# A change to a kernel

A Trainium2 kernel in raw Bass. Each change is traced through the code before it is run; then its result is given, and at the end why.

## The inputs

From the reference program:

~~~python
D_MODEL = 2048
BATCH = 1
SEQ = 256
DEPTH = 1
DEC_BATCH = 8
DEC_SEQ = 1
PAST_LEN = 2048
PAGE_SIZE = 128
S5_WIDTH = D_MODEL // 2
S5_GROUP = 16
S5_GROUPS = S5_WIDTH // S5_GROUP
S5_STATE = 64
HG_WIDTH = D_MODEL // 2
HG_HEAD_DIM = 128
HG_HEADS = HG_WIDTH // HG_HEAD_DIM
HG_CHUNK = 64
SPLIT_SIZES = (S5_WIDTH, HG_WIDTH, HG_WIDTH, HG_WIDTH, HG_WIDTH, D_MODEL, D_MODEL)
IN_COLS = sum(SPLIT_SIZES)
SPLIT_POINTS = tuple(np.cumsum(SPLIT_SIZES)[:-1].tolist())
N_GROUPS = 4
EXPERTS_PER_GROUP = 8
N_EXPERTS = N_GROUPS * EXPERTS_PER_GROUP
TOP_K = 2
D_EXPERT = 256
PLE_DIM = 256
DEEPNORM_ALPHA = (2 * DEPTH) ** 0.25
DEEPNORM_BETA = (8 * DEPTH) ** -0.25
LN_EPS = 1e-5
RMS_EPS = 1e-6
DT_MIN = 1e-3
DT_MAX = 1e-1
kernel_name = "s5_hgrn2_gated_parallel_hiermoe_decoder_step"
F32 = jnp.float32
~~~

The reference program's inputs, by name, type and shape:

~~~text
x_prompt: float32 [1, 256, 2048]
x_sample: float32 [8, 1, 2048]
p_prompt: float32 [1, 1, 256, 256]
p_sample: float32 [1, 8, 1, 256]
state_s5_re: float32 [1, 8, 64, 64]
state_s5_im: float32 [1, 8, 64, 64]
state_hgrn: float32 [1, 8, 8, 128, 128]
w_in: float32 [1, 2048, 9216]
s5_lambda_re: float32 [1, 64, 64]
s5_lambda_im: float32 [1, 64, 64]
s5_log_dt: float32 [1, 64]
s5_b_re: float32 [1, 64, 64, 16]
s5_b_im: float32 [1, 64, 64, 16]
s5_c_re: float32 [1, 64, 16, 64]
s5_c_im: float32 [1, 64, 16, 64]
s5_d: float32 [1, 1024]
s5_w_glu: float32 [1, 1024, 1024]
hg_lower_bounds: float32 [1, 1024]
hg_norm_gain: float32 [1, 128]
w_branch_a: float32 [1, 1024, 2048]
w_branch_b: float32 [1, 1024, 2048]
w_out: float32 [1, 2048, 2048]
ln1_gain: float32 [1, 2048]
ln1_bias: float32 [1, 2048]
w_group_router: float32 [1, 2048, 4]
b_group_router: float32 [1, 4]
w_expert_router: float32 [1, 2048, 32]
b_expert_router: float32 [1, 32]
w_exp_gate: float32 [1, 32, 2048, 256]
w_exp_up: float32 [1, 32, 2048, 256]
w_exp_down: float32 [1, 32, 256, 2048]
w_ple_proj: float32 [1, 256, 2048]
w_ple_gate: float32 [1, 2048, 2048]
ln2_gain: float32 [1, 2048]
ln2_bias: float32 [1, 2048]
~~~

## The kernel

This version passes the check below. Parts that the changes do not touch are left out, as marked.

~~~python
from contextlib import ExitStack
import numpy as np
import concourse.bass as bass
from concourse import mybir
F32 = mybir.dt.float32
F32R = mybir.dt.float32r
I32 = mybir.dt.int32
U32 = mybir.dt.uint32
ALU = mybir.AluOpType
ACT = mybir.ActivationFunctionType
AX_X = mybir.AxisListType.X
P = 128
D = 2048
KD = D // P
T = 256
NB = 8
NT = T + NB
HALF = 128
W = 1024
KW = W // P
NST = 32
HEADS = 8
HG = 4
GROUPS, EPG, FE = 4, 8, 256
NEXP = GROUPS * EPG
RM = 10
FILLERS = (40, 12)
FIXED = 8
WIDE = 12
PAIRS = [[2 * g, 2 * g + 1] for g in range(NEXP // 2)]
# ... lines 31 to 40 stand in the diff
NORM_ORDER = (2, 0, 1)
LEVELS = [1, 2, 4, 8, 16, 32, 64]
C_ID, C_LT, C_IO, C_MJ, C_MC, C_MB, C_CS = 0, 128, 256, 384, 388, 390, 392
C_RS = 408
C_MASK = C_RS + 512
C_END = C_MASK + 8 * 128
def shape_constants():
    r = np.arange(128)
    c = np.zeros((128, C_END), np.float32)
    c[:, C_ID:C_ID + 128] = np.eye(128)
    c[:, C_LT:C_LT + 128] = r[:, None] < r[None, :]
    c[:, C_IO:C_IO + 128] = r[None, :]
    c[:, C_MJ:C_MJ + 4] = (r[:, None] // 32) == np.arange(4)
    c[:, C_MC:C_MC + 2] = ((r[:, None] // 16) % 2) == np.arange(2)
    c[:, C_MB:C_MB + 2] = (r[:, None] // 64) == np.arange(2)
    for h in range(HG):
        c[:, C_CS + h * HG + h] = 1.0 / 128
        c[h, C_RS + h * 128:C_RS + (h + 1) * 128] = 1.0
    c[:, C_MASK:C_MASK + 128] = np.eye(128)
    for n, w in enumerate(LEVELS):
        s, t = r[:, None], r[None, :]
        c[:, C_MASK + (n + 1) * 128:C_MASK + (n + 2) * 128] = (
            (s // (2 * w) == t // (2 * w)) & (s // w % 2 == 0) & (t // w % 2 == 1))
    return c
RD = 4
RH = 2
BLK_IN, BLK_GLU, BLK_BB, BLK_BA, BLK_O, BLK_END = 0, 18, 20, 24, 28, 32
N_IN, N_GLU, N_BB, N_BA, N_O, N_END = 0, 72, 76, 84, 92, 108
SPLIT_IN = 8
def is_split(n):
# ... lines 71 to 73 left out
def build(nc, t, outs):
    base = (nc.sbuf_base + 63) // 64 * 64
    end = nc.sbuf_usable_end
    R_CONST = base
# ... lines 78 to 81 left out
    R_RAW = R_GAB + 2 * KD * NT * 4
    R_HI = R_RAW + RD * 8192
    R_AR = R_HI + RH * 8192
    assert R_AR + 59520 <= end
    used_const = [R_CONST]
    def at(name, off, shape, dt=F32):
        return nc.alloc_sbuf_tensor_at(name, shape, dt, offset=off)
    def const(name, shape, dt=F32):
        size = 4
        for s in shape[1:]:
            size *= s
        off = used_const[0]
        used_const[0] = off + (size + 31) // 32 * 32
        assert used_const[0] <= R_XT, name
        return at(name, off, shape, dt)
    ident = const("ident", [P, 128])
    lowtri = const("lowtri", [P, 128])
    iota = const("iota", [P, 128])
    ones = const("ones", [P, 128])
    small = const("small", [P, 24])
    maskJ, maskC, maskB = small[:, 0:4], small[:, 4:6], small[:, 6:8]
    colsel = small[:, 8:24].rearrange("p (h m) -> p h m", h=HG)
    rowsel_at = used_const[0]
    rowsel = const("rowsel", [HG, HG, 128])
    masks_at = used_const[0]
    masks = const("masks", [P, 8, 128])
    dskip = const("dskip", [P, KW])
    gnorm = const("gnorm", [P, 1])
    lbraw = const("lbraw", [P, KW])
    lb = const("lb", [P, KW])
# ... lines 112 to 118 stand in the diff
    ab = const("ab", [P, 2, NST])
    mag = const("mag", [P, NST])
    stats = const("stats", [P, 3, 4, 6])
    mv = const("mv", [P, 3, 2])
    rstd = const("rstd", [P, 3])
    nmr = const("nmr", [P, 3])
    XT = at("XT", R_XT, [P, KD, NT])
    U = at("U", R_Z, [P, KW, NT])
    Q = at("Q", R_Z + ZSZ, [P, KW, NT])
    FG = at("FG", R_Z + 2 * ZSZ, [P, KW, NT])
    IV = at("IV", R_Z + 3 * ZSZ, [P, KW, NT])
    G = at("G", R_Z + 4 * ZSZ, [P, KW, NT])
    GA = at("GA", R_GAB, [P, KD, NT])
    GB = at("GB", R_GAB + KD * NT * 4, [P, KD, NT])
    XH = at("XH", R_GAB, [P, KD, NT], F32R)
    XL = at("XL", R_GAB + KD * NT * 4, [P, KD, NT], F32R)
    raw = at("raw", R_RAW, [P, RD, 2048])
    lo = at("lo", R_RAW, [P, RD, 2048], F32R)
    hi = at("hi", R_HI, [P, RH, 2048], F32R)
    xtok = at("xtok", R_AR, [P, 3, D])
    Pr = at("Pr", R_AR, [P, NST, HALF])
    Pi = at("Pi", R_AR + 16384, [P, NST, HALF])
    BBT = at("BBT", R_AR + 32768, [P, 2, KW, 128])
    CT = at("CT", R_AR + 40960, [P, 2, KW, 128])
    wA = at("wA", R_AR + 49152, [P, 2, T])
    wB = at("wB", R_AR + 51200, [P, 2, T])
    ws = at("ws", R_AR + 53248, [P, 2, T])
    xst = at("xst", R_AR + 55296, [P, 2, 2, T])
    o = R_Z + 3 * ZSZ
# ... lines 148 to 184 left out
    YGL = at("YGL", R_AR + ZSZ, [P, KW, NT], F32R)
    YAH = at("YAH", R_AR + 2 * ZSZ, [P, KW, NT], F32R)
    YAL = at("YAL", R_AR + 3 * ZSZ, [P, KW, NT], F32R)
    YBH = at("YBH", R_AR + 4 * ZSZ, [P, KW, NT], F32R)
    YBL = at("YBL", R_AR + 5 * ZSZ, [P, KW, NT], F32R)
    MH = at("MH", R_Z + ZSZ, [P, KD, NT], F32R)
    ML = at("ML", R_Z + 3 * ZSZ, [P, KD, NT], F32R)
    htok = at("htok", R_AR, [P, 3, D])
    wrr = at("wrr", R_AR + 40960, [P, KD, 36])
    rbias = at("rbias", R_AR + 47104, [P, 36])
    pT = at("pT", R_AR + 50272, [P, 2, NT])
    ptok = at("ptok", R_AR + 52416, [P, 3, 256])
    HT = at("HT", R_XT, [P, KD, NT])
    plebuf = at("plebuf", sigtmp_at, [P, 4, NT])
    atok = at("atok", R_Z, [P, 3, D])
    hH = at("hH", R_AR + 24576, [P, 2, KD, 128], F32R)
    hL = at("hL", R_AR, [P, 2, KD, 128], F32R)
    hS = at("hS", R_AR + 52384, [P, KD, 128], F32R)
    assert R_AR + 52384 + 8192 <= end
    selm = at("selm", R_AR + 40960, [P, 2, 2, 256], F32R)
    sels = at("sels", R_AR + 45056, [P, 2, 256], F32R)
    SelT = at("SelT", R_AR + 47104, [P, 2, NT], F32R)
    outh = at("outh", R_AR + 16384, [P, 2, 512], F32R)
    outl = at("outl", R_AR + 20480, [P, 2, 512], F32R)
    Xg = at("Xg", R_Z + 24576, [P, KD, 256])
    mslot = [at(f"mslot{n}", off, [P, 2048]) for n, off in enumerate(
        [R_GAB + 8192 * q for q in range(4)] + [R_RAW + 8192 * q for q in range(4)] + [R_HI, R_HI + 8192])]
    gsil = at("gsil", masks_at, [P, FE])
    hid = at("hid", masks_at + 1024, [P, FE])
    hidT = at("hidT", masks_at + 2048, [P, 2, 128])
# ... lines 215 to 220 stand in the diff
    lnrow = at("lnrow", R_AR + 45568, [KD, 2, 128])
    wsum = at("wsum", R_AR + 46720, [P, 2, 36])
    wall = at("wall", R_AR + 47264, [P, 2, 36])
    diag = at("diag", sigtmp_at, [P, 2, NT])
    spread_ln = at("spread_ln", R_AR + 16384, [P, 2, NT])
    small_at = [rowsel_at]
    def router_small(name, shape, dt=F32):
        size = 4
        for x in shape[1:]:
            size *= x
        off = small_at[0]
        small_at[0] = off + (size + 31) // 32 * 32
        assert small_at[0] <= rowsel_at + 2048, name
        return at(name, off, shape, dt)
    logit = router_small("logit", [P, 3, 36])
    lg8 = router_small("lg8", [P, 3, 8])
    gmx = router_small("gmx", [P, 3, 8])
    gix = router_small("gix", [P, 3, 8], U32)
    gif = router_small("gif", [P, 3, 8])
    ing = router_small("ing", [P, 3, 8])
    emx = router_small("emx", [P, 3, 8])
    eix = router_small("eix", [P, 3, 8], U32)
    eif = router_small("eif", [P, 3, 8])
    gex = router_small("gex", [P, 3, 4])
    rsm = router_small("rsm", [P, 3, 8])
    ctmp = router_small("ctmp", [P, 3, 8])
    mem8 = router_small("mem8", [P, 2, 3, EPG])
    o = R_Z
    beats = at("beats", o, [P, NEXP - FIXED, NEXP - FIXED])
    key = at("key", o + 3200, [P, NEXP])
    place = at("place", o + 3328, [P, NEXP])
    whose = at("whose", o + 3456, [P, NEXP])
    total = at("total", o + 3584, [P, NEXP])
    choice = at("choice", o + 3712, [P, 2, 3, NEXP])
    spot = at("spot", o + 4480, [P, 2, 3, NEXP])
    spotid = at("spotid", o + 5248, [P, 2, 3])
    memn = at("memn", o + 5312, [P, 3, NEXP])
    over = at("over", o + 5696, [P, 6])
    inall = at("inall", o + 5728, [P, 3, NEXP])
    ln1 = const("ln1", [P, 2, KD])
    lnk = const("lnk", [P, 2, KD])
    warm = const("warm", [P, 1])
    oh = const("oh", [P, 3, GROUPS])
    mem = const("mem", [P, 3, NEXP])
    comb = const("comb", [P, 3, NEXP])
    rank = const("rank", [P, 3, NEXP])
    flagf = const("flagf", [P, 2])
    flag = const("flag", [P, 1], I32)
    order = const("order", [P, NEXP], I32)
    with ExitStack() as ctx:
        def sem(name):
            return ctx.enter_context(nc.semaphore(name))
        bank = [ctx.enter_context(nc.psum_tensor(f"bank{n}", [P, 512], F32)) for n in range(8)]
        s_const, s_id, s_vec = sem("const_loaded"), sem("identity_loaded"), sem("vectors_loaded")
# ... lines 275 to 280 stand in the diff
        acc_ready = sem("tile_summed")
        acc_read = [sem(f"bank{m}_read") for m in range(4)]
        sig_ready = sem("sigmoid_ready")
        misc_ready = sem("side_bank_ready")
        misc_read = {b: sem(f"side_bank{b}_read") for b in (4, 5, 6, 7)}
        chain = sem("vector_chain")
        xh_done, xt_done = sem("x_high_done"), sem("x_split_done")
        a_hi, a_lo, a_raw = sem("act_high"), sem("act_low"), sem("act_raw")
        s_ones = sem("ones_set")
        lb_diff, lb_exp = sem("lower_bound_diff"), sem("lower_bound_exp")
        dt_exp, dt_wide = sem("dt_exp"), sem("dt_wide")
        ang_ready, trig_done, abs_done = sem("angle_ready"), sem("trig_done"), sem("abs_done")
        tab_part, tab_done = sem("table_products"), sem("table_sums")
        blk_ready, ublk_ready = sem("block_forms_ready"), sem("sample_u_ready")
        bu_ready, bu_read = sem("bu_ready"), sem("bu_read")
        xt_ready, xt_used = sem("s5_x_ready"), sem("s5_x_used")
        yt_ready, gelu_done = sem("y_ready"), sem("gelu_done")
        outT, st_out = sem("states_transposed"), sem("stores_done")
        h_k, h_q, h_sc, h_scread = sem("hg_k_ready"), sem("hg_level_ready"), sem("hg_scores"), sem("hg_scores_read")
        h_kts, h_blk, h_new = sem("hg_k_decayed"), sem("hg_v_spread"), sem("hg_state_new")
        h_stq = [sem("hg_state_in0"), sem("hg_state_in1")]
        h_sto = [sem("hg_state_out0"), sem("hg_state_out1")]
        h_ms, h_sqrt, h_rstd = sem("hg_ms"), sem("hg_sqrt"), sem("hg_rstd")
        h_fin, h_done = sem("hg_final"), sem("hg_done")
        hpre, stat_done = sem("h_pre_ready"), sem("stats_taken")
        ln_var, ln_sq, ln_nmr = sem("variance"), sem("deviation"), sem("ln_scalars")
        gained = sem("gained")
        norm_act = sem("normalized")
        w_gained, diag_ready = sem("router_weights_scaled"), sem("diagonals_ready")
        ht_mul, ht_done = sem("features_normalized"), sem("features_ready")
# ... lines 311 to 352 left out
        misc = {}
# ... lines 354 to 356 left out
        def block_of(rnd, g):
            for blk, groups in enumerate(BLOCKS[rnd]):
                if g in groups:
                    return blk, groups.index(g), g == groups[-1]
# ... lines 361 to 378 left out
        for rnd, plan in enumerate(PLANS):
            for g, experts in enumerate(plan):
                for s in range(4):
# ... lines 382 to 384 left out
                    if rnd == 0 and g in PLE_AT:
                        ple_places(PLE_AT[g], PLE_SLICE.get(s, ()))
# ... lines 387 to 402 left out
        def side_read(eng, name):
            n, b, use = misc[name]
# ... lines 405 to 416 left out
        def _(pe):
            ring = [4, 5, 6, 7]
            def side(name):
# ... lines 420 to 422 left out
                misc[name] = (len(misc), b, uses[b])
# ... lines 424 to 428 left out
            def mm(out, w, x, start, stop):
                return nc.tensor.matmul(out, w, x, start=start, stop=stop)
# ... lines 431 to 435 left out
            for k in range(KD):
# ... lines 437 to 439 left out
                for tt, (t0, tn) in enumerate(TOK):
                    last = nc.tensor.transpose(b[:, t0:t0 + tn], xtok[0:tn, tt, k * 128:(k + 1) * 128],
                                               ident[0:tn, 0:tn])
# ... lines 443 to 486 left out
            def hgrn(hg, p):
                H0 = hg * HG
                if p == 0:
                    for c in range(2):
                        b = side(("v", hg, c))
                        for hh in range(HG):
                            last = nc.tensor.transpose(b[:, hh * 128:(hh + 1) * 128],
                                                       IV[:, H0 + hh, c * 128:(c + 1) * 128], ident[:, :])
                        last.then_inc(misc_ready, 1)
                    pe.wait_ge(h_k, hg + 1)
                    for name, src, h0 in (("sv", IV, H0), ("sk", kk, 0)):
                        b = side((name, hg))
                        for hh in range(HG):
                            last = nc.tensor.transpose(b[0:NB, hh * 128:(hh + 1) * 128],
                                                       src[:, h0 + hh, T:NT], ident[:, :])
# ... lines 502 to 518 left out
                if p == 8:
                    pe.wait_ge(h_kts, hg + 1)
                    for c in range(2):
                        b = side(("k", hg, c))
                        for hh in range(HG):
                            last = nc.tensor.transpose(b[:, hh * 128:(hh + 1) * 128],
                                                       kt[:, 0, hh, c * 128:(c + 1) * 128], ident[:, :])
# ... lines 526 to 570 left out
            for c in range(N_GLU):
                if c == 1:
                    pe.wait_ge(dt_wide, 1)
                    b = side("par")
                    for i in range(3):
                        last = nc.tensor.transpose(b[:, 32 * i:32 * i + 32], parnat[:, i, :],
                                                   ident[0:32, 0:32])
                    last.then_inc(misc_ready, 1)
                if c == 5 or c == 6:
                    pe.wait_ge(blk_ready, c - 4)
                    for ri in range(2):
                        for half in range(2):
                            b = side((c, ri, half))
                            for q in range(4):
                                k = half * 4 + q
                                last = nc.tensor.transpose(
                                    b[:, q * 128:(q + 1) * 128],
                                    yblk[:, ri].rearrange("p t c -> p (t c)")[:, k * 128:(k + 1) * 128],
                                    ident[:, :])
                            last.then_inc(misc_ready, 1)
                if c == 7:
                    b = side("s")
                    for q in range(4):
                        last = nc.tensor.transpose(b[:, q * 128:(q + 1) * 128], snat[:, q // 2, q % 2, :],
                                                   ident[:, :])
# ... lines 596 to 619 left out
                if c == S5_END:
# ... lines 621 to 624 left out
                    for ri in range(2):
                        last = nc.tensor.transpose(b[0:NST, ri * 128:(ri + 1) * 128], fin[:, ri, :],
                                                   ident[:, :])
                    last.then_inc(misc_ready, 1)
                    b = side("xso")
                    for q in range(4):
                        last = nc.tensor.transpose(b[:, q * 128:(q + 1) * 128],
                                                   xs[:, q // 2, (q % 2) * 128:(q % 2 + 1) * 128], ident[:, :])
# ... lines 633 to 665 left out
            for k in range(2):
                for tt, (t0, tn) in enumerate(TOK):
                    last = nc.tensor.transpose(b2[k][:, t0:t0 + tn], ptok[0:tn, tt, k * 128:(k + 1) * 128],
                                               ident[0:tn, 0:tn])
# ... lines 670 to 672 left out
            for i in range(2):
                last = nc.tensor.transpose(b[:, i * KD:(i + 1) * KD], lnrow[:, i, :], ident[0:KD, 0:KD])
# ... lines 675 to 685 left out
            def to_tokens(name, src, ready):
                def go(j):
                    pe.wait_ge(ready, j + 1)
                    for tt, (t0, tn) in enumerate(TOK):
                        b = side((name, j, tt))
                        for q in range(4):
                            last = nc.tensor.transpose(b[0:tn, q * 128:(q + 1) * 128],
                                                       src[:, 4 * j + q, t0:t0 + tn], ident[:, :])
# ... lines 694 to 697 left out
            def logits_by_token():
                b = side("log")
                pe.wait_ge(logT_read, 1)
                for tt, (t0, tn) in enumerate(TOK):
                    last = nc.tensor.transpose(b[0:tn, tt * 36:(tt + 1) * 36], logT[:, t0:t0 + tn],
                                               ident[0:36, 0:36])
# ... lines 704 to 764 left out
            def ple_tokens(cb):
                pe.wait_ge(ple_mul, 4 * cb + 4)
                for tt, (t0, tn) in enumerate(TOK):
                    b = side(("ple", cb, tt))
                    for q in range(4):
                        last = nc.tensor.transpose(b[0:tn, q * 128:(q + 1) * 128], plebuf[:, q, t0:t0 + tn],
                                                   ident[:, :])
# ... lines 772 to 778 left out
            def rest(j):
                for tt, (t0, tn) in enumerate(TOK):
                    b = side(("rest", j, tt))
                    for q in range(4):
                        last = nc.tensor.transpose(b[0:tn, q * 128:(q + 1) * 128], HT[:, 4 * j + q, t0:t0 + tn],
                                                   ident[:, :])
                    last.then_inc(misc_ready, 1)
            def slots(rnd, g):
# ... lines 787 to 792 left out
                for tt, (t0, tn) in enumerate(TOK):
                    last = nc.tensor.transpose(b[:, t0:t0 + tn], sel[tt], ident[0:tn, 0:tn])
# ... lines 795 to 899 left out
            def turn(rnd, g):
                b = side(("hid", rnd, g))
                pe.wait_ge(hid_done, first_group[rnd] + g + 1)
                for j in range(2):
                    last = nc.tensor.transpose(b[:, j * 128:(j + 1) * 128], hid[:, j * 128:(j + 1) * 128],
                                               ident[:, :])
                last.then_inc(misc_ready, 1)
            def expert_round(rnd):
                groups = len(PLANS[rnd])
# ... lines 909 to 913 left out
                for g in range(groups):
                    nxt = next_block(rnd, g)
                    def between(s):
                        if g >= 2 and s < 2:
                            scatter(rnd, g - 2, 2 * s)
                            scatter(rnd, g - 2, 2 * s + 1)
                        if (rnd, g) == (0, REST_AT):
                            rest(s)
                        if (rnd, g, s) == (0, 0, 1):
                            counts()
                        if nxt is not None:
                            gather(rnd, nxt, 2 * s)
                            gather(rnd, nxt, 2 * s + 1)
                        if s == 2:
                            slots(rnd, g)
                        if (rnd, g, s) == (0, 0, 2):
                            spread_scalars()
                        if (rnd, g, s) == (0, groups - 1, 3):
                            norm_rows(0)
                        if rnd == 0 and g in PLE_AT:
                            for kq in PLE_SLICE.get(s, ()):
                                ple_gate(PLE_AT[g], kq)
                            if s == 3:
                                ple_projection(PLE_AT[g])
                    gate_up(rnd, g, between)
                    if g:
                        down(rnd, g - 1)
                    if rnd == 0 and g in PLE_AT:
                        ple_tokens(PLE_AT[g])
                    turn(rnd, g)
                for nb in range(4):
# ... lines 945 to 956 stand in the diff
            more = pe.value_load(flag[0:1, 0:1], min_val=0, max_val=1)
            with pe.If(more > 0):
                for rnd in range(1, len(PLANS)):
                    expert_round(rnd)
                norm_rows(1)
        @block.sync
        def _(sp):
            cc = t["consts"]
            def small_inputs():
                with nc.allow_non_contiguous_dma(reason="three short vectors, a feature on each partition"):
                    sp.dma_start(dskip[:, :], t["s5_d"][0].rearrange("(k p) -> p k", p=P)).then_inc(s_vec, 16)
                    sp.dma_start(lbraw[:, :], t["hg_lower_bounds"][0].rearrange("(k p) -> p k", p=P)).then_inc(
                        s_vec, 16)
                    sp.dma_start(gnorm[:, :], t["hg_norm_gain"][0].rearrange("(k p) -> p k", p=P)).then_inc(s_vec, 16)
                for i, n in enumerate(("s5_b_re", "s5_b_im")):
                    sp.dma_start(braw[:, i], t[n][0].rearrange("(t g) n c -> (g n) t c", g=2)).then_inc(s_bc, 16)
                for i, n in enumerate(("s5_c_re", "s5_c_im")):
                    sp.dma_start(craw[:, i], t[n][0].rearrange("(k g) c n -> (g c) k n", g=8)).then_inc(s_bc, 16)
                for i, n in enumerate(("state_s5_re", "state_s5_im")):
                    sp.dma_start(snat[:, i], t[n][0].rearrange("(r b) (t g) n -> (b t) r (g n)", r=2, g=2)).then_inc(
                        s_bc, 16)
                sp.dma_start(lowtri[:, :], cc[:, C_LT:C_LT + 128]).then_inc(s_const, 16)
                sp.dma_start(iota[:, :], cc[:, C_IO:C_IO + 128]).then_inc(s_const, 16)
                sp.dma_start(small[:, :], cc[:, C_MJ:C_MJ + 24]).then_inc(s_const, 16)
                sp.dma_start(rowsel[:, :, :], cc[0:HG, C_RS:C_RS + 512].rearrange("p (h n) -> p h n", h=HG)).then_inc(
                    s_const, 16)
                sp.dma_start(masks[:, :, :], cc[:, C_MASK:C_END].rearrange("p (h n) -> p h n", h=8)).then_inc(
                    s_const, 16)
            sp.dma_start(ident[:, :], cc[:, C_ID:C_ID + 128]).then_inc(s_id, 16)
            for i in range(2):
# ... lines 987 to 1024 left out
            def expert_round(rnd):
# ... lines 1026 to 1048 left out
                for g in range(len(plan)):
# ... lines 1050 to 1053 left out
                    for s in range(4):
                        gate_up_load(g, s)
                        if rnd == 0 and g in PLE_AT:
                            ple_load(PLE_AT[g], PLE_SLICE.get(s, ()))
# ... lines 1058 to 1079 left out
        def _(pool):
            def state_view(x, h):
                return x[0, :, h].rearrange("b k v -> k b v")
            for k in range(KD):
                side_read(pool, ("x", k))
                nc.gpsimd.tensor_tensor(XL[:, k, :], XT[:, k, :], XH[:, k, :].bitcast(F32),
                                        ALU.subtract).then_inc(xt_done, 1)
            pool.wait_ge(trig_done, 3)
            for n, w in enumerate(LEVELS[:-1]):
                cr = Pr[:, :, w - 1:w].to_broadcast([P, NST, w])
                ci = Pi[:, :, w - 1:w].to_broadcast([P, NST, w])
                for i, (dst, x, y, op) in enumerate(((Pr, cr, ci, ALU.subtract), (Pi, ci, cr, ALU.add))):
# ... lines 1092 to 1109 left out
            for h in range(HEADS):
# ... lines 1111 to 1113 left out
                if h + 2 < HEADS:
                    pool.wait_ge(misc_ready, misc[("o", hg, hh)][0] + 1)
# ... lines 1116 to 1137 left out
            for i, n in enumerate(("ln2_gain", "ln2_bias")):
                pool.dma_start(ln2row[8 * i:8 * i + 8, :], t[n][0].rearrange("(r n) -> r n", r=8)).then_inc(ln2_ld, 16)
# ... lines 1140 to 1150 left out
        def _(act):
            def side(name):
                n, b, use = misc[name]
                act.wait_ge(misc_ready, n + 1)
                return bank[b], misc_read[b]
            for k in range(KD):
                b, read = side(("x", k))
                nc.scalar.activation(XH[:, k, :], b[:, 0:NT], ACT.Copy).then_inc(xh_done, 1)
                if k == 7:
                    act.wait_ge(landed[0], 16)
                    nc.scalar.activation(hi[:, 0, :], raw[:, 0, :], ACT.Copy).then_inc(hi_done, 1)
            act.wait_ge(s_par, 48)
            nc.scalar.activation(dtn[:, :], dtn[:, :], ACT.Exp).then_inc(dt_exp, 1)
            def high(n):
# ... lines 1165 to 1169 left out
                nc.scalar.activation(hi[:, s % RH, :], raw[:, n % RD, :], ACT.Copy).then_inc(hi_done, 1)
            def hgrn(hg, p):
                if p == 0:
                    for n, name in enumerate((("v", hg, 0), ("v", hg, 1), ("sv", hg), ("sk", hg))):
                        b, read = side(name)
                        if n < 2:
                            nc.scalar.activation(vtok[:, n].rearrange("p h v -> p (h v)"), b[:, :],
                                                 ACT.Copy).then_inc(read, 1)
                        else:
                            nc.scalar.activation((svtok, sktok)[n - 2][:, :], b[0:NB, :], ACT.Copy).then_inc(
                                read, 1)
                if p == 8:
                    for c in range(2):
                        b, read = side(("k", hg, c))
                        nc.scalar.activation(ktok[:, c].rearrange("p h v -> p (h v)"), b[:, :],
                                             ACT.Copy).then_inc(read, 1)
                if p == 9:
                    b, read = side(("S", hg, 0))
                    nc.scalar.activation(S0[:, :, :].rearrange("p h v -> p (h v)"), b[:, :],
                                         ACT.Copy).then_inc(read, 1)
                if 11 <= p <= 14:
                    hh = p - 11
                    b, read = side(("o", hg, hh))
                    nc.scalar.activation(O4[:, hh, :], b[:, 0:NT], ACT.Copy)
# ... lines 1194 to 1197 left out
            for c in range(N_GLU):
# ... lines 1199 to 1211 left out
                if c == 5 or c == 6:
                    for ri in range(2):
                        for half in range(2):
                            b, read = side((c, ri, half))
                            dst = (BBT, CT)[c - 5][:, ri, half * 4:half * 4 + 4, :].rearrange("p k n -> p (k n)")
                            nc.scalar.activation(dst, b[:, :], ACT.Copy,
                                                 scale=-1.0 if c == 6 and ri else 1.0).then_inc(read, 1)
                if c == 7:
                    b, read = side("s")
                    nc.scalar.activation(sT[:, :, :].rearrange("p r n -> p (r n)"), b[:, :], ACT.Copy).then_inc(
# ... lines 1222 to 1227 left out
                if c % 4 == 3:
                    for m in range(4):
# ... lines 1230 to 1244 left out
                        nc.scalar.activation(dst, src, ACT.Copy if z in (0, 3) else ACT.Sigmoid).then_inc(
                            acc_read[m], 1)
            def bulk(xh, xraw, ready):
                act.wait_ge(*ready)
                nc.scalar.activation(xh, xraw, ACT.Copy).then_inc(a_hi, 1)
# ... lines 1250 to 1255 left out
            for n in range(N_GLU, N_END):
# ... lines 1257 to 1272 left out
                if n == N_O:
                    for k in range(2):
                        b, read = side(f"p{k}")
                        nc.scalar.activation(pT[:, k, :], b[:, 0:NT], ACT.Copy).then_inc(read, 1)
                def to_htok(j):
                    for tt, (t0, tn) in enumerate(TOK):
                        b, read = side(("h", j, tt))
                        act.wait_ge(stat_done, 3 * j + tt + 1)
                        nc.scalar.activation(by_feature(htok[0:tn, tt, :])[:, 32 * j:32 * j + 32, :],
                                             b[0:tn, :].rearrange("p (f k) -> p f k", k=KD),
                                             ACT.Copy).then_inc(read, 1)
# ... lines 1284 to 1288 left out
                if n == N_END - 1:
                    to_htok(3)
                    act.wait_ge(logT_done, 1)
                    nc.scalar.activation(logT[:, :], bank[7][0:36, 0:NT], ACT.Copy).then_inc(logT_read, 1)
# ... lines 1293 to 1305 left out
            nc.scalar.activation(hS[0:NB], by_k(htok[0:NB, 2, :]), ACT.Copy).then_inc(h_high, 1)
            for tt in range(2):
                nc.scalar.activation(hH[:, tt], by_k(htok[:, tt, :]), ACT.Copy).then_inc(h_high, 1)
# ... lines 1309 to 1315 left out
            def ple_sigmoid(cb):
                if cb:
                    act.wait_ge(misc_ready, misc["ple", cb - 1, 2][0] + 1)
# ... lines 1319 to 1324 left out
            def slots(rnd, g):
                b, read = side(("st", rnd, g))
                nc.scalar.activation(SelT[:, g % 2, :], b[:, 0:NT], ACT.Copy).then_inc(read, 1)
# ... lines 1328 to 1330 left out
                for i in range(ne):
                    rows = slice(width * i, width * (i + 1))
                    last = nc.scalar.activation(combg[rows, g % 2:g % 2 + 1], b[rows, i:i + 1], ACT.Copy)
                last.then_inc(read, 1)
            def gather(rnd, blk, u):
                b, read = side(("ga", rnd, blk, u))
                n = 128 * len(BLOCKS[rnd][blk])
                for k in range(2 * u, 2 * u + 2):
                    cs = slice(k % 2 * 256, k % 2 * 256 + n)
                    last = nc.scalar.activation(Xg[:, k, 0:n], b[:, cs], ACT.Identity, bias=ln1[:, 1, k:k + 1],
                                                scale=ln1[:, 0, k:k + 1])
                last.then_inc(read, 1)
            def store(rnd, g):
                for nb in range(4):
                    down_done(act, rnd, g, nb)
                    if nb >= 2:
                        act.wait_ge(misc_ready, misc["sc", rnd, g, nb - 2, 2][0] + 1)
                    elif first_group[rnd] + g:
                        act.wait_ge(misc_ready, misc[("sc", *group_before(rnd, g), nb + 2, 2)][0] + 1)
                    else:
                        act.wait_ge(sel_ready, 2)
                    nc.scalar.activation(outh[:, nb % 2, :], bank[nb][:, :], ACT.Copy).then_inc(out_high, 1)
            def silu(rnd, g):
                gate_up_done(act, rnd, g)
                nc.scalar.activation(gsil[:, :], bank[4][:, 0:FE], ACT.Silu).then_inc(silu_done, 1)
            def turn(rnd, g):
                b, read = side(("hid", rnd, g))
                nc.scalar.activation(hidT[:, :, :].rearrange("p j s -> p (j s)"), b[:, 0:256], ACT.Copy).then_inc(
                    read, 1)
            def expert_round(rnd):
                groups = len(PLANS[rnd])
                if rnd == 1:
                    act.wait_ge(f_out, 6)
                for u in range(8):
                    gather(rnd, 0, u)
                for g in range(groups):
                    nxt = next_block(rnd, g)
                    early = 6 if nxt is not None else 0
                    if g >= 2:
                        store(rnd, g - 2)
                    if (rnd, g) == (0, 1):
                        features()
                    for u in range(early):
                        gather(rnd, nxt, u)
                    slots(rnd, g)
                    silu(rnd, g)
                    if (rnd, g) == (0, groups - 1):
# ... lines 1378 to 1383 stand in the diff
                store(rnd, groups - 2)
                store(rnd, groups - 1)
            def norm_rows(again):
                for r in range(8):
                    b, read = side(("row", again, r))
                    if r == 0:
                        gate_up_done(act, *((4, len(PLANS[4]) - 1) if again else (0, len(PLANS[0]) - 1)))
                    nc.scalar.activation(ln2[:, r // 4, (r % 4) * 512:(r % 4 + 1) * 512], b[:, :],
                                         ACT.Copy).then_inc(read, 1)
            def final_norm(again):
                act.wait_ge(f_var, again + 1)
                nc.scalar.activation(rstd[:, :], rstd[:, :], ACT.Sqrt).then_inc(f_sq, 1)
            expert_round(0)
            nc.scalar.activation(warm[:, :], ones[:, 0:1], ACT.Sqrt)
            final_norm(0)
            act.wait_ge(flag_ready, 1)
            more = act.value_load(flag[0:1, 0:1], min_val=0, max_val=1)
            with act.If(more > 0):
                for rnd in range(1, len(PLANS)):
                    expert_round(rnd)
                norm_rows(1)
                final_norm(1)
        @block.vector
        def _(dve):
            v = nc.vector
            count = [0]
            told = flagf[:, 1:2]
            def link(ins):
                count[0] += 1
                ins.then_inc(chain, 1)
            def settle():
                dve.wait_ge(chain, count[0])
            def side(name):
                n, b, use = misc[name]
                dve.wait_ge(misc_ready, n + 1)
                return bank[b], misc_read[b]
            def low(n):
                s = split_count(n)
                dve.wait_ge(hi_done, s + 1)
                v.tensor_tensor(lo[:, n % RD, :], raw[:, n % RD, :], hi[:, s % RH, :].bitcast(F32),
                                ALU.subtract).then_inc(lo_done, 1)
# ... lines 1425 to 1431 left out
            def lower_bounds():
# ... lines 1433 to 1437 left out
                link(v.tensor_tensor(lb[:, :], oml[:, :], oml[:, :], ALU.subtract))
# ... lines 1439 to 1441 left out
            def params_1():
# ... lines 1443 to 1452 left out
                link(v.tensor_scalar(par[:, 6], par[:, 6], magic, None, ALU.subtract))
# ... lines 1454 to 1460 left out
            def params_2():
# ... lines 1462 to 1482 left out
                link(v.tensor_tensor(par[:, 12], par[:, 12], par[:, 13], ALU.subtract))
# ... lines 1484 to 1487 left out
            def input_matrix():
# ... lines 1489 to 1491 left out
                for ri, (x, y, op) in enumerate(((0, 1, ALU.subtract), (1, 0, ALU.add))):
# ... lines 1493 to 1510 left out
            def last_powers(i):
# ... lines 1512 to 1516 left out
                dst, x, y, op = ((Pr, cr, ci, ALU.subtract), (Pi, ci, cr, ALU.add))[i]
# ... lines 1518 to 1529 left out
            def sample_states():
# ... lines 1531 to 1536 left out
                for ri, (x, y, op) in enumerate(((ar, ai, ALU.subtract), (ai, ar, ALU.add))):
# ... lines 1538 to 1548 left out
            def s5(tau):
# ... lines 1550 to 1563 left out
                link(v.tensor_tensor(wA[:, 1], wA[:, 1], wB[:, 0], ALU.subtract))
# ... lines 1565 to 1568 left out
                for h in range(2):
# ... lines 1570 to 1577 left out
                    link(v.tensor_tensor(x[:, 0, hs], x[:, 0, hs], wB[:, 1, hs], ALU.subtract))
# ... lines 1579 to 1649 left out
            def spread(hg, hh):
                side_read(dve, ("sv", hg))
                v.tensor_tensor(svblk[:, :, :],
                                svtok[:, hh * 128:(hh + 1) * 128].unsqueeze(1).to_broadcast([NB, NB, 128]),
                                ident[0:NB, 0:NB].unsqueeze(2).to_broadcast([NB, NB, 128]),
# ... lines 1655 to 1740 left out
            for c in range(N_GLU):
# ... lines 1742 to 1747 left out
                if c == 1:
                    params_1()
                    dve.wait_ge(s_vec, 48)
                    v.tensor_tensor(lbraw[:, :], lbraw[:, :], lbraw[:, :], ALU.subtract).then_inc(lb_diff, 1)
# ... lines 1752 to 1789 left out
            for i in range(2):
                js = slice(4 * i, 4 * i + 4)
                dve.wait_ge(a_hi, 1 + i)
                v.tensor_tensor(YGL[:, js, :], U[:, js, :], YGH[:, js, :].bitcast(F32),
                                ALU.subtract).then_inc(a_lo, 1)
            dve.wait_ge(a_hi, 3)
            v.tensor_tensor(YBL[:, :, :], G[:, :, :], YBH[:, :, :].bitcast(F32), ALU.subtract).then_inc(a_lo, 1)
            def groups_of_tokens():
# ... lines 1798 to 1819 left out
                v.tensor_tensor(gex[:, :, :], logit[:, :, 0:4], gmx[:, :, 0:1].to_broadcast([P, 3, 4]),
                                ALU.subtract).then_inc(gm_neg, 1)
# ... lines 1822 to 1828 left out
            def experts_of_tokens():
# ... lines 1830 to 1841 left out
                v.tensor_tensor(rsm[:, :, 0], emx[:, :, 1], emx[:, :, 0], ALU.subtract).then_inc(e_diff, 1)
# ... lines 1843 to 1871 left out
            def order_of_experts():
                n = NEXP - FIXED
                later = slice(FIXED, NEXP)
                link(v.scalar_tensor_tensor(out=key[:, :], in0=total[:, :], scalar=float(NEXP),
                                            in1=iota[:, 0:NEXP], op0=ALU.mult, op1=ALU.subtract))
# ... lines 1877 to 1948 left out
            def select(rnd, blk):
                plan = PLANS[rnd]
                groups = BLOCKS[rnd][blk]
                if blk >= 2:
                    dve.wait_ge(misc_ready, misc["cg", rnd, BLOCKS[rnd][blk - 2][-1]][0] + 1)
                n, width = 128 * len(groups), 128 // len(plan[groups[0]])
                ne = n // width
                buf, es = blk % 2, slice(plan[groups[0]][0], plan[groups[0]][0] + ne)
# ... lines 1957 to 1975 left out
            for n in range(N_GLU, N_END):
                for ahead in ahead_of(n):
                    low(ahead)
                if N_GLU < n <= N_BB and n % 2 == 0:
# ... lines 1980 to 1982 left out
                    v.tensor_tensor(YAL[:, js, :], U[:, js, :], YAH[:, js, :].bitcast(F32),
                                    ALU.subtract).then_inc(a_lo, 1)
                if N_BA < n <= N_O and n % 2 == 0:
# ... lines 1986 to 1988 left out
                    v.tensor_tensor(ML[:, js, :], GA[:, js, :], MH[:, js, :].bitcast(F32),
                                    ALU.subtract).then_inc(a_lo, 1)
# ... lines 1991 to 2071 left out
            def diagonals():
                for i, scalar in enumerate((rstd, nmr)):
                    for tt, (t0, tn) in enumerate(TOK):
                        last = v.tensor_scalar(diag[0:tn, i, t0:t0 + tn], ident[0:tn, 0:tn], scalar[0:tn, tt:tt + 1],
                                               None, ALU.mult)
                last.then_inc(diag_ready, 1)
            def h_low(tt, half):
                ks = slice(8 * half, 8 * half + 8)
                v.tensor_tensor(hL[:, tt, ks], by_k(htok[:, tt, :])[:, ks], hH[:, tt, ks].bitcast(F32),
                                ALU.subtract).then_inc(split_done, 1)
            def h_lows():
                dve.wait_ge(h_high, 3)
                dve.wait_ge(misc_ready, misc["ga", 0, 0, 7][0] + 1)
                v.tensor_tensor(hS[32:32 + NB], by_k(htok[0:NB, 2, :]), hS[0:NB].bitcast(F32),
                                ALU.subtract).then_inc(split_done, 1)
# ... lines 2087 to 2112 left out
            def ple_add(cb):
                for tt, (t0, tn) in enumerate(TOK):
                    b, read = side(("ple", cb, tt))
                    cs = slice(cb * 512, (cb + 1) * 512)
                    v.tensor_tensor(atok[0:tn, tt, cs], atok[0:tn, tt, cs], b[0:tn, :], ALU.add).then_inc(read, 1)
                for tt in range(3):
                    side_read(dve, ("ple", cb, tt))
# ... lines 2120 to 2141 left out
            def store(rnd, g, nb):
                dve.wait_ge(out_high, 4 * (first_group[rnd] + g) + nb + 1)
                v.tensor_tensor(outl[:, nb % 2, :], bank[nb][:, :], outh[:, nb % 2, :].bitcast(F32),
                                ALU.subtract).then_inc(out_low, 1)
            def give_back(rnd, g, more=False):
                store(rnd, g, 0)
                store(rnd, g, 1)
                scatter(rnd, g, 0)
                store(rnd, g, 2)
                scatter(rnd, g, 1)
                if more:
                    rest(0)
                store(rnd, g, 3)
                scatter(rnd, g, 2)
                scatter(rnd, g, 3)
                if more:
                    for j in range(1, 4):
                        rest(j)
            def hidden(rnd, g):
                dve.wait_ge(silu_done, first_group[rnd] + g + 1)
                side_read(dve, ("cg", rnd, g))
                v.scalar_tensor_tensor(out=hid[:, :], in0=bank[4][:, FE:2 * FE], scalar=combg[:, g % 2:g % 2 + 1],
                                       in1=gsil[:, :], op0=ALU.mult, op1=ALU.mult).then_inc(hid_done, 1)
            def expert_round(rnd):
                groups = len(PLANS[rnd])
                if rnd:
                    for tt, (t0, tn) in enumerate(TOK):
                        for cs, taken in ((slice(0, FIXED), 64 if rnd > 1 else 32), (slice(FIXED, WIDE), 64),
                                          (slice(WIDE, NEXP), 64 if rnd > 1 else 32)):
                            link(v.tensor_scalar(rank[0:tn, tt, cs], rank[0:tn, tt, cs], -float(taken), None,
                                                 ALU.add))
                    settle()
                    dve.wait_ge(misc_ready, misc["cg", rnd - 1, len(PLANS[rnd - 1]) - 1][0] + 1)
# ... lines 2175 to 2181 stand in the diff
                    hidden(rnd, g)
                    if (rnd, g) == (0, 0):
                        features()
# ... lines 2185 to 2190 stand in the diff
                give_back(rnd, groups - 2)
                if rnd == 0:
                    last_give_back(groups - 1)
                else:
                    give_back(rnd, groups - 1)
            tail = sem("final_chain")
            done = [0]
            def final_link(ins):
                done[0] += 1
                ins.then_inc(tail, 1)
            def row_statistics(nb):
                for tt, (t0, tn) in enumerate(TOK):
                    final_link(v.bn_stats(stats[0:tn, tt, nb, :], atok[0:tn, tt, nb * 512:(nb + 1) * 512]))
            def last_give_back(g):
                store(0, g, 0)
                store(0, g, 1)
                scatter(0, g, 0)
                scatter(0, g, 1)
                side_read(dve, ("sc", 0, g, 0, 2))
                side_read(dve, ("sc", 0, g, 0, 1))
                side_read(dve, ("sc", 0, g, 0, 0))
                row_statistics(0)
                store(0, g, 2)
                for tt in range(3):
                    side_read(dve, ("sc", 0, g, 1, tt))
                row_statistics(1)
                scatter(0, g, 2)
                store(0, g, 3)
                for tt in range(3):
                    side_read(dve, ("sc", 0, g, 2, tt))
# ... lines 2221 to 2223 left out
            def final_norm(again):
# ... lines 2225 to 2238 left out
                for tt, (t0, tn) in enumerate(TOK):
                    for step in range(2):
                        for half in range(2):
                            cs = slice(1024 * half, 1024 * (half + 1))
                            if step == 0:
                                v.scalar_tensor_tensor(out=ynorm[0:tn, tt, cs], in0=atok[0:tn, tt, cs],
                                                       scalar=mv[0:tn, tt, 0:1], in1=ln2[0:tn, 0, cs],
                                                       op0=ALU.subtract, op1=ALU.mult).then_inc(gained, 1)
# ... lines 2247 to 2281 left out
~~~

## The check

Each version is built for the chip and then run in the instruction-level simulator with its race detector on. The run must end, and the outputs must be finite and agree with the reference within bounds. A version can fail by a data race, a semaphore race, a deadlock, NaN or inf, wrong values, a read of memory that it has not written, or a refusal by the build. The simulator fills memory that was never written with NaN and refuses most reads of bytes that still belong to an earlier tile.

## Change 1, to the kernel above

~~~diff
--- before.py
+++ after.py
@@ -31,10 +31,10 @@
 QUADS = [[WIDE + 4 * g + i for i in range(4)] for g in range((NEXP - WIDE) // 4)]
 PLANS = [[[0, 1, 2, 3], [4, 5, 6, 7]] + QUADS[:2] + PAIRS[4:6] + QUADS[2:]] + [PAIRS] * 4
 BLOCKS = [[[0, 1], [2, 3], [4, 5], [6, 7], [8]]] + [[[2 * b, 2 * b + 1] for b in range(len(PAIRS) // 2)]] * 4
-PLE_AT = {2: 0, 3: 1, 6: 2, 7: 3}
-REST_AT = 8
+PLE_AT = {1: 0, 2: 1, 6: 2, 7: 3}
+REST_AT = 3
 FIRST_GATHER = {0: (0, 1, 2), 1: (3, 4), 2: (5, 6, 7), 3: ()}
-PLE_SLICE = {1: (0,), 2: (1,), 3: (2, 3)}
+PLE_SLICE = {1: (0,), 2: (1, 2), 3: (3,)}
 ALPHA = 2.0 ** 0.25
 LN_EPS, RMS_EPS = 1e-5, 1e-6
 TOK = [(0, 128), (128, 128), (256, 8)]
@@ -112,7 +112,9 @@
     oml = const("oml", [P, KW])
     sigtmp_at = used_const[0]
     sigtmp = const("sigtmp", [P, 2, NT])
+    xs_at = used_const[0]
     xs = const("xs", [P, 2, 256])
+    fin_at = used_const[0]
     fin = const("fin", [P, 2, NST])
     finT_at = used_const[0]
     finT = const("finT", [NST, 2, 128])
@@ -215,6 +217,9 @@
     combg = at("combg", masks_at + 3072, [P, 2])
     ln2 = at("ln2", R_Z + 24576, [P, 2, D])
     ln2row = at("ln2row", finT_at, [16, 256])
+    rowhi = at("rowhi", xs_at, [16, 256], F32R)
+    rowlo = at("rowlo", xs_at + 1024, [16, 256], F32R)
+    pick = at("pick", fin_at, [16, 16], F32R)
     ynorm = at("ynorm", R_GAB, [P, 3, D])
     logT = at("logT", R_Z + 40960, [36, NT])
     wrb = at("wrb", R_AR + 43264, [P, KD, 36])
@@ -275,6 +280,7 @@
         s_x = [sem("x_left_loaded"), sem("x_right_loaded")]
         s_par, s_bc = sem("s5_params_loaded"), sem("s5_bc_loaded")
         ln_ld, p_ld, r_ld, ln2_ld = sem("ln1_loaded"), sem("p_loaded"), sem("router_loaded"), sem("ln2_loaded")
+        row_high, row_low = sem("norm_rows_high"), sem("norm_rows_low")
         landed = [sem(f"chunk_landed{s}") for s in range(RD)]
         m_land = [sem(f"expert_chunk_landed{n}") for n in range(RM)]
         hi_done, lo_done, chunk_used = sem("high_done"), sem("low_done"), sem("chunk_used")
@@ -945,12 +951,13 @@
                     scatter(rnd, groups - 2, nb)
                 down(rnd, groups - 1, lambda nb: scatter(rnd, groups - 1, nb))
             def norm_rows(again):
-                pe.wait_ge(ln2_ld, 32)
+                pe.wait_ge(row_low, 1)
                 for r in range(8):
                     b = side(("row", again, r))
                     for q in range(2):
-                        last = mm(b[:, q * 256:(q + 1) * 256], ident[0:16, 2 * r + q:2 * r + q + 1].to_broadcast([16, 128]),
-                                  ln2row[:, :], True, True)
+                        one = pick[:, 2 * r + q:2 * r + q + 1].to_broadcast([16, 128])
+                        mm(b[:, q * 256:(q + 1) * 256], one, rowhi[:, :], True, False)
+                        last = mm(b[:, q * 256:(q + 1) * 256], one, rowlo[:, :], False, True)
                     last.then_inc(misc_ready, 1)
             expert_round(0)
             pe.wait_ge(flag_ready, 1)
@@ -1378,6 +1385,11 @@
                         norm_rows(0)
                     for u in range(early, 8 if nxt is not None else early):
                         gather(rnd, nxt, u)
+                    if (rnd, g) == (0, 8):
+                        act.wait_ge(ln2_ld, 32)
+                        act.wait_ge(misc_ready, misc["ple", 3, 2][0] + 1)
+                        nc.scalar.activation(pick[:, :], ident[0:16, 0:16], ACT.Copy)
+                        nc.scalar.activation(rowhi[:, :], ln2row[:, :], ACT.Copy).then_inc(row_high, 1)
                     if rnd == 0 and g in PLE_AT:
                         ple_sigmoid(PLE_AT[g])
                     turn(rnd, g)
@@ -2175,7 +2187,7 @@
                     select(rnd, 0)
                     select(rnd, 1)
                 for g in range(groups):
-                    if (rnd, g) == (0, 2):
+                    if (rnd, g) == (0, 1):
                         dve.wait_ge(zeroed, 6)
                     if g >= 2:
                         give_back(rnd, g - 2, (rnd, g) == (0, REST_AT))
@@ -2185,6 +2197,10 @@
                     nxt = next_block(rnd, g)
                     if nxt is not None and nxt + 1 < len(BLOCKS[rnd]):
                         select(rnd, nxt + 1)
+                    if (rnd, g) == (0, 8):
+                        dve.wait_ge(row_high, 1)
+                        v.tensor_tensor(rowlo[:, :], ln2row[:, :], rowhi[:, :].bitcast(F32),
+                                        ALU.subtract).then_inc(row_low, 1)
                     if rnd == 0 and g in PLE_AT:
                         ple_product(PLE_AT[g])
                         ple_add(PLE_AT[g])
~~~

### Trace

1. The hunks, in order.
 - `PLE_AT` becomes groups 1, 2, 6, 7. `REST_AT` goes from 8 to 3. `PLE_SLICE` puts two slices in s=2 and one in s=3.
 - `xs_at` and `fin_at` record addresses.
 - `rowhi`, `rowlo` (16×256 F32R) and `pick` (16×16 F32R) are laid at `xs_at`, `xs_at + 1024` and `fin_at`.
 - Semaphores `row_high` and `row_low` are added.
 - PE `norm_rows` waits `row_low` in place of `ln2_ld` and does two matmuls per half bank.
 - ACT at (0, 8) writes `pick` and `rowhi`.
 - DVE's `zeroed` wait moves from (0, 2) to (0, 1).
 - DVE at (0, 8) writes `rowlo`.

2. PLE move: does group 1 touch something too early? `plebuf` and `diag` share `sigtmp_at`. `spread_scalars()` runs on PE at (0, 0, 2), and the PLE gates of group 1 are issued on PE from (0, 1, 1). The Trainium skill's TensorE page says matmuls start and complete in program order, so `diag` is consumed before any gate result exists for ACT to put in `plebuf`. `features()` runs on DVE at (0, 0) and on ACT first thing at (0, 1), so the `HT` producer stands ahead of ACT's own PLE work. The bodies of `ple_gate`, `ple_sigmoid` and `down` are left out, so which banks the gates hold cannot be shown.

3. `zeroed`: `ple_add(0)` now runs at the end of g=1 on DVE and reads `atok`. The wait `dve.wait_ge(zeroed, 6)` stands at the top of g=1, so the first add follows it. The zeroing lines are left out; the printed order is sound.

4. `REST_AT` = 3: does the order on the two queues agree? PE at g=3, s=0: scatter(0,1,0), scatter(0,1,1), rest(0); s=1: scatters 2 and 3, rest(1); then rest(2), rest(3). DVE `give_back(0, 1, True)`: store 0, store 1, scatter 0, store 2, scatter 1, rest(0), store 3, scatter 2, scatter 3, rest(1..3). Scatter 2 on PE needs store 2, which precedes rest(0) on DVE. Scatter 3 needs store 3, which follows only rest(0), already issued by PE. ACT `store(0,1)` for nb=2 and 3 waits on scatters 0 and 1, issued at s=0. No circle here.

5. Bytes of the new tiles. From `sigtmp_at`: `sigtmp` 2·264·4 = 2112, `xs` 2112 to 4160, `fin` 4160 to 4416. `plebuf` is 4·264·4 = 4224 bytes, covering 0 to 4224. `rowhi` is 2112 to 3136, `rowlo` 3136 to 4160, `pick` 64 bytes at 4160 to 4224. All three lie under `plebuf`, on partitions 0 to 15. The last `plebuf` use is the transpose of `ple_tokens(3)` at g=7, and ACT waits `misc["ple", 3, 2]` before writing. DVE's `rowlo` write follows `row_high`, hence the same wait. `ln2row` at `finT_at` starts at 4416, clear of `plebuf`. No overlap while live.

6. Operands. `rowhi`, `rowlo` and `pick` are F32R written by ACT or DVE and read by PE from SBUF; the moving width is 256. Each half bank takes a start matmul, then an accumulating one. The second half's start clears the bank's written bits, as the Trainium skill's PSUM page states, but the first half's pair is finished by then and its data stays. Values: one-hot times high plus one-hot times low gives the row. `pick` has no semaphore of its own, yet `rowhi` follows it on ACT, whose queue the Trainium skill's PSUM page calls strict FIFO.

7. Who sets `row_low`, and can it be set when PE needs it? `PLANS[0]` has 2 groups of four, `QUADS[:2]` = 2, `PAIRS[4:6]` = 2, and `QUADS[2:]`: QUADS has (32 − 12)/4 = 5 entries, so 3. The total is 9, and `groups - 1` = 8. `BLOCKS[0]` also ends at 8.

 PE: `if (rnd, g, s) == (0, groups - 1, 3): norm_rows(0)`, that is at (0, 8, 3). Its first line is `pe.wait_ge(row_low, 1)`.

 DVE: `row_low` is raised only by the `rowlo` subtraction at (0, 8), after `hidden(rnd, g)` and `dve.wait_ge(row_high, 1)`.

 ACT: `row_high` is raised only by the `rowhi` copy in the new block at (0, 8).

8. Where does that ACT block stand? ACT's body for g=8 reads: `store(0, 6)`, `slots`, `silu(rnd, g)`, then `if (rnd, g) == (0, groups - 1): norm_rows(0)`, then the late gathers (an empty range, no next block), then the new block, then `turn`. With `groups - 1` = 8, ACT enters its own `norm_rows(0)` before the copy that raises `row_high`. That routine starts with `side(("row", again, r))` for r=0, which does `act.wait_ge(misc_ready, n + 1)` for PE's row 0.

9. Can `misc_ready` reach that count without PE's row? It is raised by PE, once per side, in the order that numbers `misc`. The row 0 entry is raised by `last.then_inc(misc_ready, 1)` after PE's wait on `row_low`. PE's later sides come after it in PE's own program, so nothing lifts the count.

 So: PE at `row_low` ≥ 1 with value 0; DVE at `row_high` ≥ 1 with value 0 (or held earlier, in `hidden`, by `silu_done`); ACT inside `norm_rows(0)` for r=0, or already in `silu` if the group's last matmul stands behind `between(3)`. Each variant leaves the `rowhi` copy behind a wait that only PE beyond `row_low` can satisfy.

10. Could another path raise either semaphore? Each has one `then_inc` in the diff and its name is new. Both sit under (0, 8), and no earlier group runs them. The circle holds on every schedule.

11. Weighing: the side-bank and PLE reorderings show no failure on printed lines, and the tile overlaps are closed by the `misc["ple", 3, 2]` wait. The three-engine circle is certain, at the last group of round 0, before any output is normalized. The forecast is that the run stops there with PE, ACT and DVE waiting on one another.

Verdict before the run: it deadlocks (chance of passing: 3 in 100).

### Result

The version deadlocked.

~~~text
DeadlockException: Deadlock detected!
simulate(): machine quiescent with 17 timeline(s) still parked — deadlock:
  core 0 I-20242: parked on SemWait { wait: SyncWait { sync_type: semaphore, id: 212, ant_name: Some("expert_chunk_used"), wait_mode: sem_ge_imm, wait_value: Some(197), wait_reg: None }, receive_overhead_ns: 0 }
  core 0 I-25918: parked on SemWait { wait: SyncWait { sync_type: semaphore, id: 136, ant_name: Some("side_bank_ready"), wait_mode: sem_ge_imm, wait_value: Some(283), wait_reg: None }, receive_overhead_ns: 4 }
  core 0 I-30685: parked on SemWait { wait: SyncWait { sync_type: semaphore, id: 111, ant_name: Some("norm_rows_high"), wait_mode: sem_ge_imm, wait_value: Some(1), wait_reg: None }, receive_overhead_ns: 7 }
[cut]
~~~

## Trying a fix

Steps 7 to 9 found it: "side_bank_ready" 283 is ACT's row 0 wait, "norm_rows_high" 1 DVE's; the cut message shows no row_low wait. ACT must raise row_high before norm_rows(0). DVE standing past hidden proves silu finished, so directly after silu suffices.

~~~diff
--- before.py
+++ after.py
@@ -1382,8 +1382,4 @@
                     slots(rnd, g)
                     silu(rnd, g)
-                    if (rnd, g) == (0, groups - 1):
-                        norm_rows(0)
-                    for u in range(early, 8 if nxt is not None else early):
-                        gather(rnd, nxt, u)
                     if (rnd, g) == (0, 8):
                         act.wait_ge(ln2_ld, 32)
@@ -1391,4 +1387,8 @@
                         nc.scalar.activation(pick[:, :], ident[0:16, 0:16], ACT.Copy)
                         nc.scalar.activation(rowhi[:, :], ln2row[:, :], ACT.Copy).then_inc(row_high, 1)
+                    if (rnd, g) == (0, groups - 1):
+                        norm_rows(0)
+                    for u in range(early, 8 if nxt is not None else early):
+                        gather(rnd, nxt, u)
                     if rnd == 0 and g in PLE_AT:
                         ple_sigmoid(PLE_AT[g])
~~~

ACT now writes pick and rowhi before waiting for row 0. DVE then writes rowlo and raises row_low, PE makes the rows, and ACT reads them. The "ple" 3 transposes are issued in group 7, so that wait adds no circle, and it still protects plebuf. No count or space changes. The remaining risk is a race or wrong value in the moved PLE work or the new row matmuls, hidden until now; it looks modest. Chance of passing: 86 in 100.

The patched version passed the check.

The pass confirms that raising `row_high` ahead of ACT's `norm_rows(0)` opens the circle; the patched version was not run on a chip. The patch cures the fault, adds no wait and gives up no part of the change. That "side_bank_ready" 283 is ACT's row 0 wait is likely only: the message names no engine, and the count rests on left-out sides. No printed line needs a further mend.

## Why change 1 failed

The rule comes from the code: on one engine's queue a wait holds everything behind it, so an instruction that feeds another engine has to stand ahead of any wait of its own engine that can be met only after that feed.

In the passing kernel PE's `norm_rows` waited on `ln2_ld`, which the two `ln2row` loads issued from the Pool queue raise, so the operands of PE's rows were made by neither ACT nor DVE.

A chip would hang too: the Trainium skill's page on debugging hangs lists unsatisfiable semaphore waits as a cause.

The trace in hindsight. The forecast was right. Steps 7 to 9 decided it, and they hold. So do the counts on recounting: 5 QUADS, 9 groups, 2112, 4160, 4224 and 4416 bytes.

Step 9 left open that ACT was "already in `silu`", or DVE in `hidden`. DVE's wait on `row_high` stands behind `hidden`, so `silu` of group 8 had finished and ACT was likely in `norm_rows(0)`. That is why a place directly after `silu` was early enough.

Steps 2, 3 and 4 rested partly on left-out bodies (`ple_gate`, the zeroing, `scatter`), and step 8's empty gather range on the unprinted `next_block`. The patched version keeps those reorderings and the overlaid tiles of step 5, so the check accepts them together; no run tested one of these hunks alone.

To carry over. When a routine on one engine comes to wait on a new hand-off from other engines, check that each producing instruction stands in its engine's program before any wait of that engine that only the routine's result can satisfy.
